# A change to a kernel

A Trainium2 kernel in Tile. Each change is traced through the code before it is run; then its result is given, and at the end why.

## The inputs

From the reference program:

~~~python
D_MODEL = 1024
BATCH = 1
SEQ = 2048
DEPTH = 1
N_META = 16
BLOCK = 128
PAD = BLOCK - N_META
HEAD_DIM = 64
SB_HEADS = 8
SB_WIDTH = SB_HEADS * HEAD_DIM
SWA_Q_HEADS = 16
SWA_KV_HEADS = 2
SWA_GROUP = SWA_Q_HEADS // SWA_KV_HEADS
SWA_WIDTH = SWA_Q_HEADS * HEAD_DIM
SWA_KV_WIDTH = SWA_KV_HEADS * HEAD_DIM
WINDOW = 128
ROPE_THETA = 10000.0
RMS_EPS = 1e-6
SPLITS = (SB_WIDTH, SB_WIDTH, SB_WIDTH, SWA_WIDTH, SWA_KV_WIDTH, SWA_KV_WIDTH, SB_WIDTH, SWA_WIDTH, D_MODEL, D_MODEL)
IN_COLS = sum(SPLITS)
kernel_name = "hybrid_stickbreak_swa_sink_gated"
_drawn_inputs = setup_inputs
def setup_inputs(seed: int = 0) -> dict:
    key = jax.random.key(seed)
    ks = jax.random.split(key, 10)
    f32 = jnp.float32
    x = jax.random.normal(ks[0], (BATCH, SEQ, D_MODEL), f32)
    meta_tokens = jax.random.normal(ks[1], (N_META, D_MODEL), f32)
    norm_gain = 1.0 + 0.02 * jax.random.normal(ks[2], (DEPTH, D_MODEL), f32)
    w_in = jax.random.normal(ks[3], (DEPTH, D_MODEL, IN_COLS), f32) * D_MODEL ** -0.5
    w_branch_sb = jax.random.normal(ks[4], (DEPTH, SB_WIDTH, D_MODEL), f32) * SB_WIDTH ** -0.5
    w_branch_swa = jax.random.normal(ks[5], (DEPTH, SWA_WIDTH, D_MODEL), f32) * SWA_WIDTH ** -0.5
    w_out = jax.random.normal(ks[6], (DEPTH, D_MODEL, D_MODEL), f32) * D_MODEL ** -0.5
    attn_sinks = jax.random.normal(ks[7], (DEPTH, SWA_Q_HEADS), f32)
    final_norm_gain = 1.0 + 0.02 * jax.random.normal(ks[8], (D_MODEL,), f32)
    return {"x": x, "meta_tokens": meta_tokens, "norm_gain": norm_gain, "w_in": w_in,
            "w_branch_sb": w_branch_sb, "w_branch_swa": w_branch_swa, "w_out": w_out,
            "attn_sinks": attn_sinks, "final_norm_gain": final_norm_gain}
def setup_inputs(seed=0):
    import zlib
    import numpy as np
    out = dict(_drawn_inputs(seed))
    spreads = {}
    factors = {'meta_tokens': 4.942, 'norm_gain': 8.0, 'attn_sinks': 8.0, 'final_norm_gain': 3.0}
    for name, (base, spread) in spreads.items():
        noise = np.random.default_rng([zlib.crc32(name.encode()), seed]).standard_normal(out[name].shape)
        drawn = base * np.exp(spread * noise) if base else spread * noise
        out[name] = __import__('jax').numpy.asarray(drawn.astype(out[name].dtype))
    for name, factor in factors.items():
        out[name] = (out[name] * factor).astype(out[name].dtype)
    return out
~~~

## The kernel

This version passes the check below. Parts that the changes do not touch are left out, as marked.

~~~python
from contextlib import ExitStack
import concourse.bass as bass
import concourse.tile as tile
from concourse import mybir
from concourse._compat import with_exitstack
F32 = mybir.dt.float32
F32R = mybir.dt.float32r
I32 = mybir.dt.int32
AF = mybir.ActivationFunctionType
ALU = mybir.AluOpType
AX = mybir.AxisListType
PSUM = bass.MemoryType.PSUM
DRAM = bass.MemoryType.DRAM
P = 128
D = 1024
KT = D // P
SEQ = 2048
NM = 16
GT = 512
RW = GT + NM
NB = SEQ // P
EPS = 1e-6
# ... lines 23 to 30 left out
AB = 6
QW = 6.0
C_SBQ, C_SBK, C_SBV, C_SWQ, C_SWK, C_SWV, C_SBZ, C_SWZ, C_GSB, C_GSW = (
# ... lines 34 to 37 left out
def tile_kernel(ctx, tc, x, xt, meta, metat, gain, w_in, w_sb, w_sw, w_out, sinks, fgain,
                cost, sint, ident_c, sel_c, out):
    nc = tc.nc
    V, A, G, T = nc.vector, nc.scalar, nc.gpsimd, nc.tensor
    def DMA(dst, src):
        nc.sync.dma_start(*(t.bitcast(F32) if t.dtype == F32R else t for t in (dst, src)))
    ctx.enter_context(tc.manual_schedule(engines={mybir.EngineType.PE}))
    cp = ctx.enter_context(tc.tile_pool(name="const", bufs=1, side="left"))
    dp = ctx.enter_context(tc.tile_pool(name="dram", bufs=1, space=DRAM))
    pp = ctx.enter_context(tc.tile_pool(name="ps", bufs=1, space=PSUM))
    def ps(tag):
        return pp.tile([P, 512], F32, tag=tag, name="ps_" + tag, bufs={"g": 2, "z": 2, "zm": 1, "t": 2, "o": 1}[tag])
# ... lines 50 to 71 left out
    vd = [[dram(f"vd{p}_{g}", [2, P, 4, P], F32R) for g in range(4)] for p in range(4)]
    zs = [[dram(f"zs{p}_{g}", [P, GT]) for g in range(4)] for p in range(4)]
    zw = [[dram(f"zw{p}_{g}", [P, GT]) for g in range(4)] for p in range(8)]
    gs = [[dram(f"gs{p}_{g}", [P, GT]) for g in range(4)] for p in range(8)]
    gw = [[dram(f"gw{p}_{g}", [P, GT]) for g in range(4)] for p in range(8)]
    od = [[dram(f"od{p}_{g}", [P, GT]) for g in range(4)] for p in range(4)]
    ow = [[dram(f"ow{p}_{g}", [P, GT]) for g in range(4)] for p in range(8)]
    ksv = dram("ksv", [P, 4, P], F32R)
    vsv = dram("vsv", [P, 2 * P], F32R)
    vsplit, hsplit = [False], [True]
    def split(h, l, src):
        if hsplit[0]:
            A.copy(h, src)
        else:
            G.tensor_scalar(h, src, 1.0, 1.0, op0=ALU.mult, op1=ALU.mult)
        (V if vsplit[0] else G).tensor_tensor(l, src, f32(h), op=ALU.subtract)
    def evac_split(h, l, acc, scale=1.0):
        A.activation(h, acc, AF.Copy, scale=scale)
        V.scalar_tensor_tensor(l, acc, scale, f32(h), op0=ALU.mult, op1=ALU.subtract)
    def rsqrt(r, ssq, pool):
        V.tensor_scalar(ssq, ssq, 1.0 / D, EPS, op0=ALU.mult, op1=ALU.add)
        A.activation(r, ssq, AF.Ln)
        A.activation(r, r, AF.Exp, scale=-0.5)
        t = pool.tile([P, 4], F32, tag="nwt", name="nwt", bufs=2)[:r.shape[0], :r.shape[1]]
        V.tensor_tensor(t, r, r, op=ALU.mult)
        V.tensor_tensor(t, t, ssq, op=ALU.mult)
        V.tensor_scalar(t, t, -0.5, 1.5, op0=ALU.mult, op1=ALU.add)
        V.tensor_tensor(r, r, t, op=ALU.mult)
    clock = [0.0]
    def weave(main, side, ratio, credit=0.0):
        for c in main:
            clock[0] += c
            credit = min(credit + c * ratio, 6.0)
            while credit > 0:
                n = next(side, None)
                if n is None:
                    credit = float("-inf")
                    break
                if n == 0:
                    credit = 0.0
                    break
                credit -= n
        return credit
    def chain(*gens):
        for g in gens:
            yield from g
    def drain(*gens):
        for _ in chain(*gens):
            pass
    wp = ctx.enter_context(tc.tile_pool(name="w", bufs=1, side="right"))
    kept = {}
    put_off, ready = [], {}
    def load(c0, w=w_in):
        raw = wp.tile([P, KT, P], F32, tag="raw", name="raw", bufs=2)[:, :w.shape[2], :]
        DMA(raw, w[c0 // P])
        return raw
    def weights(c0, w=w_in, raw=None):
        if c0 in ready:
            return ready.pop(c0)
        n = w.shape[2]
        wh, wl = (wp.tile([P, KT, P], F32R, tag=t, name=t, bufs=3)[:, :n, :] for t in ("wh", "wl"))
        key = w.name, c0
        if key in kept:
            for t, k in zip((wh, wl), kept.pop(key)):
                DMA(t, k)
            return wh, wl
        raw = load(c0, w) if raw is None else raw
        split(wh, wl, raw)
        kept[key] = [dram(f"{t}_{w.name}_{c0}", [P, n, P], F32R) for t in "hl"]
        for t, k in zip((wh, wl), kept[key]):
            if put_off is None:
                DMA(k, t)
            else:
                put_off.append((k, t))
        return wh, wl
    cst = ExitStack()
    def rings():
        lp = cst.enter_context(tc.tile_pool(name="cl", bufs=1, side="left"))
        return lambda dt=F32R: lp.tile([P, GT], dt, tag="L", name="ringl", bufs=32)
    def gated(src, zz, k, g, ring, stg):
# ... lines 152 to 154 left out
        V.tensor_tensor(a, a, b, op=ALU.mult)
        h, l = ring(), ring()
        A.copy(h, a)
        V.tensor_tensor(l, a, f32(h), op=ALU.subtract)
        return h, l
    def finish(ringl, osw, first):
        cp = cst.enter_context(tc.tile_pool(name="wb", bufs=1, side="right"))
        banks = iter(range(1 << 30))
        def bank():
            return ps("gzt"[next(banks) % 3])
        def ringr(dt=F32R):
            return cp.tile([P, GT], dt, tag="R", name="ringr", bufs=32)
        def small(tag, bufs):
            return cp.tile([P, GT], F32, tag=tag, name=tag, bufs=bufs)
        fg = cp.tile([P, D], F32, name="fg")
        DMA(fg, fgain.to_broadcast([P, D]))
        def project(acc, ws, ox):
            nk = len(ox)
            for k in range(nk):
                (wh, wl), (h, l) = ws, ox[k]
# ... lines 175 to 177 left out
        for half, groups in enumerate(halves):
            part, merged, wo = {}, {}, {}
            def out_weights(k, ch):
                raw = small("a", AB)
                DMA(raw, w_out[0, k * P:(k + 1) * P, ch * GT:(ch + 1) * GT])
                h, l = wo[k, ch] = ringr(), ringr()
                A.copy(h, raw)
                V.tensor_tensor(l, raw, f32(h), op=ALU.subtract)
# ... lines 186 to 188 left out
            for d, g in order:
                if d == 4 and g == groups[0]:
                    osb = {(k, g): gated(od, zs, k, g, ringr, lambda: small("a", AB)) for g in groups for k in range(4)}
                if d not in ws_of:
                    ws_of[d] = first if half == d == 0 else weights(d * P, w_sw)
                ws = ws_of[d]
                acc = bank()
                project(acc, ws, [osw[k, g] for k in range(8)])
                gt = small("gt", 3)
                DMA(gt, gw[d][g])
                part[d, g] = ringr(F32)
                V.tensor_tensor(part[d, g], acc, gt, op=ALU.mult)
            for d in range(8):
                ws = weights(d * P, w_sb)
                for g in groups:
                    acc = bank()
                    project(acc, ws, [osb[k, g] for k in range(4)])
                    gt = small("gt", 3)
                    DMA(gt, gs[d][g])
                    V.tensor_tensor(gt, acc, gt, op=ALU.mult)
                    V.tensor_tensor(gt, gt, part[d, g], op=ALU.add)
                    mh, ml = merged[d, g] = ringl(), ringl()
# ... lines 211 to 221 stand in the diff
                            row = g * GT + t * P
                            if ch == 0:
                                res[t] = cp.tile([P, D], F32, tag="xr", name="res", bufs=3)
                                DMA(res[t], x[row:row + P, :])
                            acc = bank()
                            ts = slice(t * P, (t + 1) * P)
                            for k in range(KT):
                                (mh, ml), (wh, wl) = merged[k, g], wo[k, ch]
                                T.matmul(acc, lhsT=mh[:, ts], rhs=wh, start=k == 0, stop=False)
                                T.matmul(acc, lhsT=mh[:, ts], rhs=wl, start=False, stop=False)
                                T.matmul(acc, lhsT=ml[:, ts], rhs=wh, start=False, stop=k == KT - 1)
                            r = res[t][:, cs]
                            V.tensor_tensor(r, acc, r, op=ALU.add)
                            sq = cp.tile([P, GT], mybir.dt.bfloat16, tag="a", name="sq", bufs=AB)
# ... lines 236 to 253 stand in the diff
            osw = osw2
    fst = ExitStack()
    xp = fst.enter_context(tc.tile_pool(name="x", bufs=1, side="right"))
    tp = fst.enter_context(tc.tile_pool(name="tmp", bufs=1, side="right"))
    xh, xl = {}, {}
    def tmp(dt=F32, rows=P):
        return tp.tile([rows, GT], dt, tag="tmp", name="tmp", bufs=7)
    def ring_x(dt=F32):
        return tp.tile([P, GT], dt, tag="xs", name="xs", bufs=XS)
    def sums():
        return tp.tile([P, 2, 4], F32, tag="ssq", name="ssq", bufs=2)
    def squares(src, rows, n):
        ssq = sums()
        for i in range(n):
            for f in range(2):
                t = ring_x()
# ... lines 270 to 278 stand in the diff
        acc = ps("t")
# ... lines 280 to 287 stand in the diff
        A.copy(rb, spread(rs, P, 4))
        return rb
    def x_tiles(key, n):
        xh[key] = xp.tile([P, KT, GT], F32R, tag=f"xh{n}", name="xh")
        xl[key] = xp.tile([P, KT, GT], F32R, tag=f"xl{n}", name="xl")
    def normal(g, k, t, rb):
        V.scalar_tensor_tensor(t, t, gn[:, k:k + 1], rb, op0=ALU.mult, op1=ALU.mult)
        A.copy(xh[g][:, k, :], t)
        yield
        V.tensor_tensor(xl[g][:, k, :], t, f32(xh[g][:, k, :]), op=ALU.subtract)
    def prep(g, rs):
        x_tiles(g, g % 2)
        rb = scale_rows(rs)
        for k in range(KT):
            t = ring_x()
            DMA(t, xt[g, k])
            drain(normal(g, k, t, rb))
    def prep_meta(rs):
        t = ring_x()[:, :KT * NM].rearrange("p (k t) -> p k t", k=KT)
        DMA(t, metat.rearrange("(k p) t -> p k t", p=P))
# ... lines 308 to 313 stand in the diff
        wh, wl = w
        for k in range(KT):
            T.matmul(acc, lhsT=wh[:, k, :], rhs=xh[g][:, k, :], start=k == 0, stop=False)
            T.matmul(acc, lhsT=wh[:, k, :], rhs=xl[g][:, k, :], start=False, stop=False)
            T.matmul(acc, lhsT=wl[:, k, :], rhs=xh[g][:, k, :], start=False, stop=k == KT - 1)
            if k < KT - 1 or pm is not None:
                yield 0.65
        if pm is not None:
            gemm_meta(pm, w)
    def gemm_meta(pm, w):
        for k in range(KT):
            for t in w:
                T.matmul(pm[:48, :P], lhsT=mx[:, k, :], rhs=t[:, k, :], start=k == 0 and t is w[0],
                         stop=k == KT - 1 and t is w[1])
    def meta_sum(pm):
        t = tp.tile([NM, P], F32, tag="ms", name="ms", bufs=2)
        A.copy(t, pm[32:48, :P])
        V.tensor_tensor(t, pm[0:NM, :P], t, op=ALU.add)
        return t
    def meta_cols(ms, bank="zm"):
# ... lines 334 to 341 stand in the diff
        yield 0.65
    def sb_k(p):
        def use(g, acc, ms):
            h, l = tmp(F32R), tmp(F32R)
            evac_split(h, l, acc)
            for i, t in enumerate((h, l)):
# ... lines 348 to 354 stand in the diff
                    for i, t in enumerate((h, l)):
                        DMA(kd[p][3][i][:, GT:], t)
                pending.append(later)
        return weights(C_SBK + p * P), use, True
    def sb_q(p):
        def use(g, acc, ms):
            h, l = tmp(F32R), tmp(F32R)
            evac_split(h, l, acc, 0.125)
            DMA(qd[p][g][0], h)
            DMA(qd[p][g][1], l)
        return weights(C_SBQ + p * P), use, False
    def to_rows(acc, hv, lv):
        t = tmp()
        A.copy(t, acc)
        def later():
            tr = ps("zm")
            for i in range(4):
                T.transpose(tr[:, i * P:(i + 1) * P], t[:, i * P:(i + 1) * P], ident)
            evac_split(hv, lv, tr.rearrange("p (b a d) -> p b a d", b=4, a=2))
        return later
    def meta_rows(ms, hv, lv):
# ... lines 376 to 391 stand in the diff
            A.copy(t, acc)
            V.tensor_tensor(d[:, :GT - 1], t[:, 1:], acc[:, :GT - 1], op=ALU.subtract)
            f0 = p % 2 * 8
            A.copy(vf[:, f0 + g % 2 * 4:f0 + g % 2 * 4 + 4], t.rearrange("p (b q) -> p b q", b=4)[:, :, 0])
            def join(nxt):
                V.tensor_tensor(d[:, GT - 1:], nxt, t[:, GT - 1:], op=ALU.subtract)
                if g % 2 == 0:
                    A.copy(vn[:, p:p + 1], t[:, 0:1])
            def rows():
                tr = ps("zm")
                for i in range(4):
                    T.transpose(tr[:, i * P:(i + 1) * P], d[:, i * P:(i + 1) * P], ident)
                vt = tp.tile([P, 4, 2, P], F32R, tag="vt", name="vt", bufs=1)
                evac_split(vt[:, :, :, 0:64], vt[:, :, :, 64:128], tr.rearrange("p (b a d) -> p b a d", b=4, a=2))
                DMA(vd[p][g].rearrange("a p b d -> p b a d"), vt)
            def firsts():
                tr = ps("zm")
                T.transpose(tr[:8, :P], vf[:, f0:f0 + 8], ident)
                vb = tmp(F32R)[:8, :2 * P].rearrange("p (a d) -> p a d", a=2)
                meta_rows(tr[:8, :P], vb[:, :, 0:64], vb[:, :, 64:128])
                DMA(vm[64 + 4 * g:72 + 4 * g, p], vb)
            def meta():
                mc = meta_cols(ms)
                m = tmp()
                mv, md = m[:, :NM + 1], m[:, 32:32 + NM]
                G.memset(mv[:, NM:], 0.0)
                A.copy(mv[:, :NM], mc)
                V.tensor_tensor(md, mv[:, 1:], mv[:, :NM], op=ALU.subtract)
                join(mv[:, 0:1])
                def turned():
                    tr = ps("t")
                    T.transpose(tr[:NM, :P], md, ident)
                    meta_rows(tr[:NM, :P], vm[0:NM, p, :, 0:64], vm[0:NM, p, :, 64:128])
                    A.copy(vm[32:32 + NM, p], f32(vm[0:NM, p]))
                    rows()
                soon.append(turned)
            if ms is None:
# ... lines 429 to 435 stand in the diff
            e = tmp()
            A.activation(e, acc, AF.Sigmoid)
            if silu:
                V.tensor_tensor(e, acc, e, op=ALU.mult)
            DMA(dst[g], e)
        return weights(c0), use, False
    def tiles_by_tile(makes, groups, meta=False):
        for mk in makes:
# ... lines 444 to 458 stand in the diff
        ct = sp.tile([P, 2 * GT], F32, name="ct")
        sn = sp.tile([P, 2 * GT], F32, name="sn")
        DMA(ct, cost[:, groups[0] * GT:(groups[0] + 2) * GT])
        DMA(sn, sint[:, groups[0] * GT:(groups[0] + 2) * GT])
        if half == 0:
            cm = sp.tile([P, NM], F32, name="cm")
            sm = sp.tile([P, NM], F32, name="sm")
            DMA(cm, cost[:, SEQ:])
            DMA(sm, sint[:, SEQ:])
            V.memset(f32(kk[:, :, 8 * P:]), 0.0)
            V.memset(f32(vv[:, 8]), 0.0)
        else:
            DMA(kk[:, :, 8 * P:], ksv)
            DMA(vv[:, 8].rearrange("p a d -> p (a d)"), vsv)
        def rope(acc, c, s, t, u, scale):
            for o in range(0, P, 64):
                A.activation(u[o:o + 32], acc[o + 32:o + 64], AF.Copy, scale=scale)
                A.activation(u[o + 32:o + 64], acc[o:o + 32], AF.Copy, scale=scale)
            V.scalar_tensor_tensor(t, acc, scale, c, op0=ALU.mult, op1=ALU.mult)
            V.tensor_tensor(u, u, s, op=ALU.mult)
            G.tensor_tensor(t, t, u, op=ALU.add)
        def put_k(t, c0, n):
            cs = slice(c0, c0 + n)
            for a in range(2):
                r = slice(64 * a, 64 * a + 64)
                o = slice(64 - 64 * a, 128 - 64 * a)
                for d in (r, o):
                    A.copy(kk[d, 2 * a, cs], t[r])
                for d in (r, o):
                    V.tensor_tensor(kk[d, 2 * a + 1, cs], t[r], f32(kk[r, 2 * a, cs]), op=ALU.subtract)
        def cols(n):
            return slice(n * GT, (n + 1) * GT)
        def sw_k():
            def use(g, acc, ms):
                n = g - groups[0]
                t = tmp()
                rope(acc, ct[:, cols(n)], sn[:, cols(n)], t, tmp(), 1.0)
                put_k(t, n * GT, GT)
                if ms is not None:
                    def later():
                        t, u = (tmp()[:, :NM] for _ in range(2))
                        rope(meta_cols(ms), cm, sm, t, u, 1.0)
                        put_k(t, 8 * P, NM)
                    pending.append(later)
            return weights(C_SWK), use, True
        def sw_v():
            def use(g, acc, ms):
                n = g - groups[0]
                rows = to_rows(acc, vv[:, 4 * n:4 * n + 4, :, 0:64], vv[:, 4 * n:4 * n + 4, :, 64:128])
                def later():
                    rows()
                    if ms is not None:
                        meta_rows(ms, vv[:NM, 8, :, 0:64], vv[:NM, 8, :, 64:128])
                    if half == 0 and n == 0:
                        DMA(ksv, kk[:, :, 0:P])
                        DMA(vsv, vv[:, 0].rearrange("p a d -> p (a d)"))
                pending.append(later)
            return weights(C_SWV), use, True
        qs = {}
        def sw_q(p):
            def use(g, acc, ms):
                n = g - groups[0]
                t = tmp()
                rope(acc, ct[:, cols(n)], sn[:, cols(n)], t, tmp(), 0.125)
                q = sp.tile([P, 2, GT], F32R, tag="q", name="q", bufs=QB)
                for a in range(2):
                    r = slice(64 * a, 64 * a + 64)
                    o = slice(64 - 64 * a, 128 - 64 * a)
                    A.copy(q[r, a, :], t[r])
                    V.tensor_tensor(q[o, a, :], t[r], f32(q[r, a, :]), op=ALU.subtract)
                qs[p, g] = q, clock[0] + QW
            return weights(C_SWQ + p * P), use, False
        def scores(s, g, i, st):
# ... lines 532 to 534 left out
            edge = half == 0 and blk == 7
# ... lines 536 to 538 left out
            for pr in range(2):
                acc = ps("z")
# ... lines 541 to 546 left out
                nk = NM if edge else P
                A.copy(sc[:, 2 * pr:2 * pr + 2, :nk], av[:, :, 1, :nk])
# ... lines 549 to 551 left out
            for hh in range(4):
                A.activation(sc[:, hh, :], sc[:, hh, :], AF.Exp, bias=nm[:, hh:hh + 1], accum_out=den[:, hh:hh + 1])
            V.reciprocal(den, den)
            V.tensor_tensor(sc[:, :, :P], sc[:, :, :P], den.unsqueeze(2).to_broadcast([P, 4, P]), op=ALU.mult)
            st["sc"] = sc
        dv = []
        def differences(b):
            w = tmp().rearrange("p (b a d) -> p b a d", b=2, a=2)
            V.tensor_tensor(w, f32(vv[:, b:b + 2]), f32(vv[:, b + 1:b + 3]), op=ALU.subtract)
            t = tmp()[:, :2 * P].rearrange("p (b a d) -> p b a d", b=2, a=2)
            V.tensor_tensor(t, w[:, :, :, 0:64], w[:, :, :, 64:], op=ALU.add)
            d = ring_x(F32R).rearrange("p (b a d) -> p b a d", b=2, a=2)
            A.copy(d[:, :, :, 0:64], t)
            V.tensor_tensor(d[:, :, :, 64:], t, f32(d[:, :, :, 0:64]), op=ALU.subtract)
            dv.extend([d[:, 0], d[:, 1]])
        def turn(s, g, i, st):
            tr = ps("t")
            for hh in range(4):
                T.transpose(tr[:, hh * P:(hh + 1) * P], st["sc"][:, hh, :P], ident)
            ph, pl, ch, cl = (sp.tile([P, 4, P], F32R, tag=t, name=t, bufs=1) for t in ("ph", "pl", "ch", "cl"))
            evac_split(ph, pl, tr.rearrange("p (a k) -> p a k", a=4))
            for full, cur in ((ph, ch), (pl, cl)):
                G.affine_select(out=cur, in_=f32(full), pattern=[[0, 4], [-1, P]],
                                compare_op=ALU.is_ge, fill=0.0, base=0, channel_multiplier=1)
            st["p"] = (ph, pl, ch, cl)
        def values(s, g, i, st):
# ... lines 578 to 581 left out
            o = ps("o")
            vc, vp = dv[blk][:, kv, :], vv[:, blk + 1, kv, :]
            ph, pl, ch, cl = (t.rearrange("p a k -> p (a k)") for t in st["p"])
            for j, (lv, rp) in enumerate(((vp, ph), (vp, pl), (vc, ch), (vc, cl))):
                T.matmul(o, lhsT=lv, rhs=rp, start=j == 0, stop=j == 3)
            t = tmp(rows=64)
            A.copy(t, o[64:128])
            ov = o[0:64].rearrange("p (b a q) -> p b a q", b=2, a=2)
            tv = t.rearrange("p (b a q) -> p b a q", b=2, a=2)
            for a in range(2):
                V.tensor_tensor(os_[0][64 * a:64 * a + 64, :, i * P:(i + 1) * P],
                                ov[:, :, a, :], tv[:, :, a, :], op=ALU.add)
# ... lines 594 to 616 left out
    def stick(groups, bp):
# ... lines 618 to 625 left out
        def load_kv(h, g):
# ... lines 627 to 630 left out
            for c in range(g, 4):
# ... lines 632 to 634 left out
                cs = slice(c0, c0 + GT + (NM if c == 3 else 0))
                DMA(kt[h][0:64, cs], kd[p][c][0][r])
                DMA(kt[h][64:128, cs], kd[p][c][1][r])
                v = vc[h, c] = bp.tile([P, 4, P], F32R, tag="v", name="vc", bufs=5)
                DMA(v, vd[p][c][a])
        def load_q(h, g):
            p, a = divmod(h, 2)
            r = slice(64 * a, 64 * a + 64)
            q1 = bp.tile([P, GT], F32R, tag="q1", name="q1", bufs=2)
            q2 = bp.tile([P, GT], F32R, tag="q2", name="q2", bufs=2)
# ... lines 645 to 649 left out
        def row(h, g, n, j):
# ... lines 651 to 657 left out
            end = b0 + nb == NB
            w = nb * P + (NM if end and nb < 4 else 0)
            k0 = (b0 - 4 * groups[0]) * P
            own = end and nb == 4
            z = ps("z")
            zm = ps("zm") if own else None
            for t, qt in enumerate(st["q"]):
                lq = qt[:, j * P:(j + 1) * P]
                T.matmul(z[:, :w], lhsT=lq, rhs=kt[h][:, k0:k0 + w], start=t == 0, stop=t == 1)
                if own:
                    T.matmul(zm[:, :NM], lhsT=lq, rhs=kt[h][:, k0 + w:k0 + w + NM], start=t == 0, stop=t == 1)
            r = bp.tile([P, RW], F32, tag="row", name="row", bufs=12)
            A.activation(r[:, :w], z[:, :w], AF.Sigmoid, scale=-1.0)
            if own:
                A.activation(r[:, w:w + NM], zm[:, :NM], AF.Sigmoid, scale=-1.0)
                w += NM
# ... lines 674 to 676 left out
            V.tensor_tensor_scan(r[:, :w], r[:, :w], r[:, :w], last[j] if n else 1.0, op0=ALU.mult, op1=ALU.min)
            last[j] = r[:, w - 1:w]
            rows_of[h, g, n, j] = r
        def turn(h, g, n, i):
            i = 3 - i if n == 0 else i
            nr = i + 1 if n == 0 else 4
            tr = ps("t")
# ... lines 684 to 687 left out
            wh = bp.tile([P, GT], F32R, tag="wh", name="wth", bufs=3)
            wl = bp.tile([P, GT], F32R, tag="wl", name="wtl", bufs=3)
            evac_split(wh[:, :m], wl[:, :m], tr[:, :m])
            av_todo.append((h, g, vc[h, g + n][:, i, :], wh[:, :m], wl[:, :m], n == 0 and i == 3, i == (0 if g == 3 else 3) and g + n == 3))
        def turn_meta(h, g):
            p, a = divmod(h, 2)
            tr = ps("zm")
            for j in range(4):
                T.transpose(tr[:NM, j * P:(j + 1) * P], rows_of[h, g, 3 - g, j][:, GT - P * j:GT - P * j + NM], ident)
            w = wm[g % 2]
            evac_split(w[0:NM], w[32:32 + NM], tr[:NM])
            av_todo.append((h, g, vm[:, p, a, :], w, None, False, False))
        def values():
            h, g, v, wh, wl, first, last = av_todo.pop(0)
            st = state[h, g]
            if first:
                st["o"] = ps("o")
            o = st["o"]
            n = wh.shape[1]
            for r in (wh, wl):
                if r is not None:
                    T.matmul(o[:, :n], lhsT=v, rhs=r, start=first and r is wh, stop=last and r is wl)
            if last:
                p, a = divmod(h, 2)
                t = tmp(rows=64)
                A.copy(t, o[64:128])
                V.tensor_tensor(t, o[0:64], t, op=ALU.add)
                DMA(od[p][g][64 * a:64 * a + 64], t)
            return 0.22 if wl is None else 0.43
        steps = [(h, g, n, j) for h in range(8) for g in reversed(groups) for n in range(4 - g) for j in range(4)]
        n = len(steps)
        turned = []
        for s in range(n + LT + 3):
            if s < n:
                row(*steps[s])
                yield 0.45
            t = s - LT
            if 0 <= t < n:
                if sum(steps[t][1:3]) == steps[t][3] == 3:
                    turn_meta(*steps[t][:2])
                    turned.append(s)
                    yield 0.43
                turn(*steps[t])
                turned.append(s)
                yield 0.43
            while av_todo and turned[0] < s - 1:
                del turned[0]
                yield values()
    sbt = [lambda p=p, f=f: f(p) for f, p in ((sb_k, 0), (sb_k, 1), (sb_q, 0), (sb_v, 0), (sb_v, 1), (sb_q, 1),
                                              (sb_k, 2), (sb_v, 2), (sb_q, 2), (sb_k, 3), (sb_v, 3), (sb_q, 3))]
    gts = ([lambda p=p: gate(C_SBZ + p * P, zs[p], True) for p in range(4)]
# ... lines 739 to 741 left out
    halves = ([2, 3], [0, 1])
    g0, g1 = halves[0]
    with (tc.tile_pool(name="start", bufs=1, side="left") as bp,
          tc.manual_schedule(engines={mybir.EngineType.DVE, mybir.EngineType.Activation, mybir.EngineType.SP})):
        hsplit[0] = vsplit[0] = True
        raws, accs, ms = [], {}, [None] * 3
        def unscaled(g, k, t):
            DMA(t, xt[g, k])
            uh, ul = xh["u", g][:, k, :], xl["u", g][:, k, :]
            A.activation(uh, t, AF.Copy, scale=gn[:, k:k + 1])
            V.scalar_tensor_tensor(ul, t, gn[:, k:k + 1], f32(uh), op0=ALU.mult, op1=ALU.subtract)
        def wide(g, i):
            t = bp.tile([P, D], F32, tag="row0", name="row0", bufs=3)
            DMA(t, x[g * GT + i * P:g * GT + (i + 1) * P, :])
            return t
        def square(t, ssq, i, f=0):
            A.activation(t, t, AF.Square, accum_out=ssq[:, f, i:i + 1])
        def products(g, n, tag):
            accs[g, n] = ps(tag)
            drain(gemm(accs[g, n], ts[n][0], ("u", g)))
        def meta_product(n):
            pm = ps("zm")
            gemm_meta(pm, ts[n][0])
            ms[n] = meta_sum(pm)
        def out_of(g, n, rb):
            t = tmp()
            V.tensor_tensor(t, accs[g, n], rb, op=ALU.mult)
            yield
            ts[n][1](g, t, ms[n] if g == g0 else None)
        def in_turns(*gens):
# ... lines 772 to 798 stand in the diff
        xl["u", g1] = bp.tile([P, KT, GT], F32R, tag="ul", name="ul")
# ... lines 800 to 848 stand in the diff
            vsplit[0] = True
            if not m:
# ... lines 851 to 871 stand in the diff
            drain(side)
            flush_all()
# ... lines 874 to 896 stand in the diff
                        A.preload_act_table_set("natural_log_exp_and_others")
                else:
                    drain(tiles_by_tile([mk], groups))
                for k, g in todo[:4]:
                    osw[k, g] = gated(ow, zw, k, g, ringl, tmp)
                del todo[:4]
            for k, g in todo:
                osw[k, g] = gated(ow, zw, k, g, ringl, tmp)
    first = weights(0, w_sw)
    fst.close()
    finish(ringl, osw, first)
    cst.close()
_OUT = (2048, 1024)
def kernel(**inputs):
    import numpy as np
    import concourse.bacc as bacc
    from concourse.bass_utils import run_bass_kernel_spmd
    a = {k: np.asarray(v) for k, v in inputs.items()}
    half = 32
    inv = np.power(10000.0, (-np.arange(half, dtype=np.float32) / np.float32(half)).astype(np.float64)).astype(np.float32)
    pos = np.arange(SEQ + NM - 1, -1, -1, dtype=np.float32)
# ... lines 918 to 922 left out
    arrays = {
        "x": a["x"][0, ::-1],
        "xt": a["x"][0, ::-1].reshape(4, GT, KT, P).transpose(0, 2, 3, 1),
        "meta": a["meta_tokens"][::-1],
# ... lines 927 to 941 left out
    args = [nc.dram_tensor(f"in_{k}", v.shape, mybir.dt.from_np(v.dtype), kind="ExternalInput").ap()
            for k, v in arrays.items()]
    args.append(nc.dram_tensor("out_0", _OUT, F32, kind="ExternalOutput").ap())
# ... lines 945 to 948 left out
~~~

## The check

Each version is built for the chip and then run in the instruction-level simulator with its race detector on. The run must end, and the outputs must be finite and agree with the reference within bounds. A version can fail by a data race, a semaphore race, a deadlock, NaN or inf, wrong values, a read of memory that it has not written, or a refusal by the build. The simulator fills memory that was never written with NaN and refuses most reads of bytes that still belong to an earlier tile. Tile gives a tile its slot at its first write; tiles of one tag take their slots in the order in which the code first writes them, while other ready work may be reordered; a deadlock over slots is found when the kernel is built.

## Change 1, to the kernel above

~~~diff
--- before.py
+++ after.py
@@ -211,11 +211,10 @@
                     A.copy(mh, gt)
                     V.tensor_tensor(ml, gt, f32(mh), op=ALU.subtract)
                 out_weights(d, 0)
-            for k in range(KT):
-                out_weights(k, 1)
             for g in groups:
                 for t0 in range(0, 4, 2):
                     res, ssq = {}, {}
+                    end = (half, g, t0) == (1, groups[1], 2)
                     for ch in range(2):
                         cs = slice(ch * GT, (ch + 1) * GT)
                         for t in (t0, t0 + 1):
@@ -236,18 +235,38 @@
                             if ch == 0:
                                 ssq[t] = cp.tile([P, 2], F32, tag="ssq", name="ssq2", bufs=4)
                             A.activation(sq, r, AF.Square, accum_out=ssq[t][:, ch:ch + 1])
+                            if end and t == 3:
+                                V.tensor_tensor(r, r, fg[:, cs], op=ALU.mult)
+                                if ch == 0:
+                                    s0 = cp.tile([P, 1], F32, tag="rs", name="rs2", bufs=4)
+                                    V.tensor_scalar(s0, ssq[t][:, 0:1], 1.0 / D, EPS, op0=ALU.mult, op1=ALU.add)
+                        if (g, t0, ch) == (groups[0], 0, 0):
+                            for k in range(KT):
+                                out_weights(k, 1)
                     for t in (t0, t0 + 1):
                         row = g * GT + t * P
+                        if end and t == 3:
+                            s1 = ssq[t][:, 1:2]
+                            rs, u = (cp.tile([P, 1], F32, tag="rs", name="rs2", bufs=4) for _ in range(2))
+                            A.activation(rs, s1, AF.Ln, bias=s0, scale=1.0 / D)
+                            A.activation(rs, rs, AF.Exp, scale=-0.5)
+                            V.tensor_scalar(u, s1, 1.0 / D, s0, op0=ALU.mult, op1=ALU.add)
+                            V.scalar_tensor_tensor(u, rs, rs, u, op0=ALU.mult, op1=ALU.mult)
+                            V.tensor_scalar(u, u, -0.5, 1.5, op0=ALU.mult, op1=ALU.add)
+                            a, b = (res[t][:, ch * GT:(ch + 1) * GT] for ch in range(2))
+                            A.activation(a, a, AF.Copy, scale=rs)
+                            V.tensor_scalar(b, b, rs, u, op0=ALU.mult, op1=ALU.mult)
+                            DMA(out[row:row + P, GT:], b)
+                            A.activation(a, a, AF.Copy, scale=u)
+                            DMA(out[row:row + P, :GT], a)
+                            continue
                         V.tensor_tensor(ssq[t][:, 0:1], ssq[t][:, 0:1], ssq[t][:, 1:2], op=ALU.add)
                         rs = cp.tile([P, 1], F32, tag="rs", name="rs2", bufs=4)
                         rsqrt(rs, ssq[t][:, 0:1], cp)
                         for ch in range(2):
                             cs = slice(ch * GT, (ch + 1) * GT)
                             V.scalar_tensor_tensor(res[t][:, cs], res[t][:, cs], rs, fg[:, cs], op0=ALU.mult, op1=ALU.mult)
-                            if (half, g, t) == (1, groups[1], 3):
-                                DMA(out[row:row + P, cs], res[t][:, cs])
-                        if (half, g, t) != (1, groups[1], 3):
-                            DMA(out[row:row + P, :], res[t])
+                        DMA(out[row:row + P, :], res[t])
                 if half == 0:
                     g2 = halves[1][g - groups[0]]
                     osw2.update({(k, g2): gated(ow, zw, k, g2, ringl, lambda: small("a", AB)) for k in range(8)})
@@ -270,9 +289,9 @@
                 DMA(t[:rows], src[i * rows:(i + 1) * rows, f * GT:(f + 1) * GT])
                 A.activation(t[:rows], t[:rows], AF.Square, accum_out=ssq[:rows, f, i:i + 1])
         return ssq
-    def scales(ssq, rows, n):
+    def scales(ssq, rows, n, tag="rs"):
         V.tensor_tensor(ssq[:rows, 0, :n], ssq[:rows, 0, :n], ssq[:rows, 1, :n], op=ALU.add)
-        rs = tp.tile([P, 4], F32, tag="rs", name="rs", bufs=2)
+        rs = tp.tile([P, 4], F32, tag=tag, name="rs", bufs=2)
         rsqrt(rs[:rows, :n], ssq[:rows, 0, :n], tp)
         return rs
     def spread(rs, rows, n):
@@ -280,8 +299,8 @@
         for i in range(n):
             T.transpose(acc[:, i * rows:(i + 1) * rows], rs[:rows, i:i + 1].to_broadcast([rows, P]), ident[:rows, :rows])
         return acc[:, :n * rows]
-    def group_scales(g):
-        return scales(squares(x[g * GT:(g + 1) * GT, :], P, 4), P, 4)
+    def group_scales(g, tag="rs"):
+        return scales(squares(x[g * GT:(g + 1) * GT, :], P, 4), P, 4, tag)
     def scale_rows(rs, rb=None):
         if rb is None:
             rb = tp.tile([P, GT], F32, tag="rb", name="rb", bufs=1)
@@ -308,6 +327,7 @@
         rows = spread(rs, NM, 1)
         V.tensor_tensor(t, t, gn.unsqueeze(2).to_broadcast([P, KT, NM]), op=ALU.mult)
         V.tensor_tensor(t, t, rows.unsqueeze(1).to_broadcast([P, KT, NM]), op=ALU.mult)
+        yield
         A.copy(mx[:, :, 0:NM], t)
         V.tensor_tensor(mx[:, :, 32:], t, f32(mx[:, :, 0:NM]), op=ALU.subtract)
     def gemm(acc, w, g, pm=None):
@@ -334,8 +354,8 @@
         tr = ps(bank)
         T.transpose(tr[:, :NM], ms, ident[:NM, :NM])
         return tr[:, :NM]
-    def col_tile(w, g, use, first=False):
-        acc = ps("g")
+    def col_tile(w, g, use, first=False, bank="g"):
+        acc = ps(bank)
         pm = ps("zm") if first else None
         yield from gemm(acc, w, g, pm)
         use(g, acc, None if pm is None else meta_sum(pm))
@@ -348,7 +368,7 @@
                 DMA(kd[p][g][i][:, :GT], t)
             if ms is not None:
                 def later():
-                    mc = meta_cols(ms, "zm" if p != 1 else "t")
+                    mc = meta_cols(ms, "t" if p < 2 else "zm")
                     h, l = tmp(F32R)[:, :NM], tmp(F32R)[:, :NM]
                     A.copy(h, mc)
                     V.tensor_tensor(l, mc, f32(h), op=ALU.subtract)
@@ -376,16 +396,16 @@
         mv = ms.rearrange("p (a d) -> p a d", a=2)
         A.copy(hv, mv)
         V.tensor_tensor(lv, mv, f32(hv), op=ALU.subtract)
-    pending, soon = [], []
+    pending, soon, late = [], [], []
     def flush(queue):
         todo = queue[:]
         del queue[:]
         for f in todo:
             f()
     def flush_all():
-        while soon or pending:
-            flush(soon)
-            flush(pending)
+        while soon or late or pending:
+            for queue in (soon, late, pending):
+                flush(queue)
     def sb_v(p):
         def use(g, acc, ms):
             t, d = tmp(), tmp()
@@ -429,7 +449,7 @@
                 join(vn[:, p:p + 1] if g % 2 else vf[:, f0 + 4:f0 + 5])
             pending.append(rows if ms is None else meta)
             if g % 2 == 0:
-                pending.append(lambda: soon.append(firsts))
+                pending.append(lambda: late.append(firsts))
         return weights(C_SBV + p * P), use, "back"
     def gate(c0, dst, silu):
         def use(g, acc, ms):
@@ -444,15 +464,15 @@
             w, use, wants = mk()
             for n, g in enumerate(reversed(groups) if wants == "back" else groups):
                 yield from lagged(col_tile(w, g, use, meta and wants and n == 0))
-    def by_group(ts, groups, meta=False):
-        for n, g in enumerate(groups):
+    def by_group(ts, groups, meta=False, bank="g"):
+        for g in groups:
             for w, use, wants in ts:
-                yield from lagged(col_tile(w, g, use, meta and wants and n == 0))
+                yield from lagged(col_tile(w, g, use, meta, bank))
     def lagged(gen):
         for n, c in enumerate(gen):
             yield c
-            if n in (1, 6):
-                flush(soon if n == 1 else pending)
+            if n in (2, 4, 6):
+                flush({2: soon, 4: late, 6: pending}[n])
     def window(half, groups, sp):
         kk = sp.tile([P, 4, 9 * P], F32R, name="kk")
         vv = sp.tile([P, 9, 2, P], F32R, name="vv")
@@ -772,27 +792,30 @@
             live = list(gens)
             while live:
                 live = [i for i in live if next(i, i) is not i]
+        ssq0, ssq1 = sums(), sums()
+        for t in (ssq0, ssq1):
+            V.memset(t, 0.0)
         ts = [sbt[0]()]
         x_tiles(("u", g0), 1)
         for k in range(KT):
             raws.append(bp.tile([P, GT], F32, tag="raw0", name="raw0", bufs=KT))
             unscaled(g0, k, raws[k])
-        ts.extend([sbt[2](), sbt[1]()])
-        rsm = scales(squares(meta, NM, 1), NM, 1)
+        ts.append(sbt[2]())
+        ssm = squares(meta, NM, 1)
+        ts.append(sbt[1]())
         products(g0, 0, "g")
         products(g0, 1, "g")
-        prep_meta(rsm)
-        ssq0, ssq1 = sums(), sums()
-        for t in (ssq0, ssq1):
-            V.memset(t, 0.0)
-        rows = [wide(g0, i) for i in range(3)]
-        for i, t in enumerate(rows):
-            square(t, ssq0, i)
-        rows = [ring_x() for _ in range(2)]
-        for f, t in enumerate(rows):
-            DMA(t, x[g0 * GT + 3 * P:g0 * GT + 4 * P, f * GT:(f + 1) * GT])
-        for f, t in enumerate(rows):
-            square(t, ssq0, 3, f)
+        metas = prep_meta(scales(ssm, NM, 1))
+        next(metas)
+        def blocks(g):
+            r = slice(g * GT + 3 * P, (g + 1) * GT)
+            ts = [(wide(g, i), i, 0) for i in range(3)] + [(ring_x(), 3, f) for f in range(2)]
+            for t, i, f in ts[3:]:
+                DMA(t, x[r, f * GT:(f + 1) * GT])
+            return ts
+        for t, i, f in blocks(g0):
+            square(t, ssq0, i, f)
+        drain(metas)
         rs = scales(ssq0, P, 4)
         products(g0, 2, "z")
         xh["u", g1] = bp.tile([P, KT, GT], F32R, tag="uh", name="uh")
@@ -800,49 +823,46 @@
         for k in range(KT):
             if k == 2:
                 rb0 = scale_rows(rs, bp.tile([P, GT], F32, tag="rb0", name="rb0"))
-            unscaled(g1, k, bp.tile([P, GT], F32, tag="raw1", name="raw1", bufs=4))
+            unscaled(g1, k, bp.tile([P, GT], F32, tag="raw1", name="raw1", bufs=4) if k < 4 else tmp())
         products(g1, 0, "z")
         x_tiles(g0, 0)
-        rows = [wide(g1, i) for i in range(3)]
+        todo = blocks(g1)
         raw2 = [load(c) for c in (C_SWK, C_SWV)]
-        for k, t in put_off[:2]:
+        for k, t in put_off:
             DMA(k, t)
+        del put_off[:]
         for k in range(0, KT, 2):
+            if k == 6:
+                hsplit[0] = False
+                ready.update({c: weights(c, raw=raw) for c, raw in zip((C_SWK, C_SWV), raw2)})
             in_turns(*(normal(g0, j, raws[j], rb0) for j in (k, k + 1)))
             if k == 2:
                 meta_product(0)
-            if k:
-                square(rows[k // 2 - 1], ssq1, k // 2 - 1)
-        t = wide(g1, 3)
-        for k, t_ in put_off[2:]:
-            DMA(k, t_)
-        del put_off[:]
-        square(t, ssq1, 3)
+            for t, i, f in todo[:2]:
+                square(t, ssq1, i, f)
+            del todo[:2]
         products(g1, 1, "o")
+        rs = scales(ssq1, P, 4)
         meta_product(2)
-        hsplit[0] = False
-        ready.update({c: weights(c, raw=raw) for c, raw in zip((C_SWK, C_SWV), raw2)})
         new = [ring_x() for _ in range(4)]
         for k, t in enumerate(new):
             DMA(t, xt[g1, k])
-        in_turns(*(out_of(g0, n, rb0) for n in range(2)))
-        rs = scales(ssq1, P, 4)
         products(g1, 2, "t")
         rb1 = scale_rows(rs)
+        in_turns(*(out_of(g0, n, rb0) for n in range(3)))
+        x_tiles(g1, 1)
+        for k in range(4, KT):
+            new.append(ring_x())
+            DMA(new[k], xt[g1, k])
+        for k in range(0, KT, 2):
+            in_turns(*(normal(g1, j, new[j], rb1) for j in (k, k + 1)))
         for k, t in put_off:
             DMA(k, t)
-        x_tiles(g1, 1)
-        in_turns(out_of(g0, 2, rb0), normal(g1, 0, new[0], rb1))
-        for k in range(1, KT):
-            if k >= 4:
-                new.append(ring_x())
-                DMA(new[k], xt[g1, k])
-        in_turns(*(normal(g1, j, new[j], rb1) for j in (1, 2)))
-        in_turns(*(normal(g1, j, new[j], rb1) for j in (3, 4)))
-        in_turns(*(normal(g1, j, new[j], rb1) for j in (5, 6, 7)))
     put_off = None
     for n in range(3):
         drain(out_of(g1, n, rb1))
+    held = pending[:]
+    del pending[:]
     for half, groups in enumerate(halves):
         with tc.tile_pool(name=f"swa{half}", bufs=1, side="left") as sp:
             m = half == 0
@@ -851,21 +871,23 @@
                 ts = [mk() for mk in sbt[:3]]
                 rs = rs1
             if not m:
-                drain(by_group(ts[:2], groups[:1]))
                 prep(groups[1], rs)
-                drain(by_group(ts[2:], groups[:1]), by_group(ts, groups[1:]))
+                drain(by_group(ts, groups[:1]), by_group(ts, groups[1:]))
             if m:
                 late_consts()
             sw_k, sw_v, sw_q, attend, ending = window(half, groups, sp)
             q = [[lambda p=p: sw_q(p) for p in (2 * s, 2 * s + 1)] for s in range(4)]
             steps = [(s, g) for s in range(4) for g in groups]
             if m:
-                drain(by_group([sw_k(), sw_v()], groups, m))
+                ws = [sw_k(), sw_v()]
+                drain(by_group(ws, groups[:1]))
+                pending.extend(held)
+                drain(by_group(ws, groups[1:], True, "z"))
             else:
                 drain(tiles_by_tile([sw_k, sw_v], groups))
             drain(tiles_by_tile(q[0], groups[:1]), tiles_by_tile(sbt[3:4], groups, m))
             main = chain(*[chain(tiles_by_tile(q[s], [g]), tiles_by_tile(sbt[3 + j:4 + j], groups, m))
-                           for j, (s, g) in enumerate(steps) if j], tiles_by_tile([sbt[11], *gts[:2]], groups, m))
+                           for j, (s, g) in enumerate(steps) if j], tiles_by_tile([sbt[11], *gts[:3]], groups, m))
             side = attend()
             weave(main, side, 4 * 2.15 / 20.8 * SR)
             ending.append(1)
@@ -874,23 +896,25 @@
         with tc.tile_pool(name=f"sb{half}", bufs=1, side="left") as bp:
             vsplit[0] = False
             side = stick(groups, bp)
-            drain(tiles_by_tile(gts[2:3], groups))
+            drain(tiles_by_tile(gts[3:4], groups))
+            rest = 25 if half == 0 else 23
+            cost_sb = 8 * sum(4 * (4 - g) for g in groups) * 1.31 + 16 * 0.75
+            ratio = cost_sb / ((rest - 4) * 10.4)
+            left = weave(tiles_by_tile(gts[4:14], groups), side, ratio)
             if half == 0:
                 rs0, rs1 = (group_scales(g) for g in halves[1])
-            n_mid = 22 if half == 0 else 20
-            cost_sb = 8 * sum(4 * (4 - g) for g in groups) * 1.31 + 16 * 0.75
-            weave(tiles_by_tile(gts[3:3 + n_mid], groups), side, cost_sb / (n_mid * 10.4))
+            weave(tiles_by_tile(gts[14:rest], groups), side, ratio, left)
             drain(side)
         if half == 0:
-            ts = [mk() for mk in gts[3 + n_mid:]]
+            ts = [mk() for mk in gts[rest:]]
             drain(by_group(ts, groups[:1]), by_group(ts[:1], groups[1:]))
             prep(halves[1][0], rs0)
             drain(by_group(ts[1:], groups[1:]))
         else:
             ringl = rings()
             osw = {}
-            todo = [(k, g) for k in range(8) for g in halves[0]]
-            for mk in gts[3 + n_mid:]:
+            todo = [(k, g) for g in halves[0] for k in range(8)]
+            for mk in gts[rest:]:
                 if mk is gts[-1]:
                     with tc.manual_schedule(engines={mybir.EngineType.Activation}):
                         drain(tiles_by_tile([mk], groups))
~~~

### Trace

1. The diff, hunk by hunk.
 - finish: `out_weights(k, 1)` moves behind the first row block's ch 0 half. The last block (`end and t == 3`) gets its own norm: tags "rs", "xr" and `fg`.
 - `scales` and `group_scales` gain a `tag` argument, default "rs", pool `tp`.
 - prep_meta becomes a generator with a `yield` before the `mx` writes.
 - col_tile and by_group take `bank`; sb_k's meta_cols uses "t" for p < 2.
 - A third queue `late` is added. Flushes are at n = 2, 4, 6.
 - Start phase: `ssq0, ssq1 = sums(), sums()` and their memsets move to the front. The meta squares are split from their scales. `blocks(g)` loads rows with three `wide` tiles and two `ring_x` tiles. raw1 uses `tmp()` for k >= 4. Weights, scales and products are reordered.
 - `held` carries pending closures into the window phase.
 - Main loop: gate counts, weave ratio, `todo` order.

2. finish, `out_weights` move. For g = groups[0], t0 = 0, ch = 0, the matmuls read `wo[k, 0]`, written by `out_weights(d, 0)` in the d loop. After that half, `(g, t0, ch) == (groups[0], 0, 0)` holds once per half and writes `wo[k, 1]` for eight k. The first read of `wo[k, 1]` is at ch = 1. Tag "R" has 32 slots: 8 x 2 for ch 0 and 8 x 2 for ch 1 make 32, and the earlier R users (osb, part) have had their last reads in the d loop. This closes.

3. finish, tail norm. At end, t = 3: ch 0 multiplies r by `fg` after `A.activation(sq, r, AF.Square, ...)`, which read the unscaled r, so the sum of squares is unscaled. `s0 = ssq[:,0]/D + EPS`. Then rs = exp(-0.5 ln(s1/D + s0)), u = s1/D + s0, u = rs*rs*u, u = 1.5 - 0.5u. a becomes a*rs then a*u; b becomes b*rs*u. That is the same Newton step as `rsqrt`. Tag "rs" with 4 slots holds s0, rs, u and the t = 2 scale: four. s0 is first written in the ch loop, before the others, and the t = 2 tile follows; nothing exceeds four. The [P,1] operands are in SBUF. This closes.

4. prep_meta as a generator. `metas = prep_meta(...)`, `next(metas)` runs to the yield, `drain(metas)` writes `mx`. `meta_product(0)` comes later and reads `mx`, so the bytes are written first. Its `spread` uses bank "t", two slots, read on DVE before the yield. Closed.

5. Start phase, tag "ssq". The lines are `return tp.tile([P, 2, 4], F32, tag="ssq", name="ssq", bufs=2)`, which no hunk alters. The new order of the tiles of this tag:
 - tile 1, ssq0: first write `V.memset(t, 0.0)`.
 - tile 2, ssq1: first write, the second memset.
 - tile 3, ssm: `ssm = squares(meta, NM, 1)` calls `ssq = sums()`, and its first write is `A.activation(t[:rows], t[:rows], AF.Square, accum_out=ssq[:rows, f, i:i + 1])`.
 Can a slot be free for tile 3?

6. Last uses of the first two. ssq0 is accumulated by `square(t, ssq0, i, f)` and read in `rs = scales(ssq0, P, 4)`. ssq1 is accumulated in the `todo` loop in the normal passes and read by `rs = scales(ssq1, P, 4)` after `products(g0... )` and `products(g1, 1, "o")`. Both come in the code after `squares(meta, NM, 1)`. So slots 0 and 1 are both held when tile 3 asks.

7. Could reordering let tile 3 wait until ssq0 is released? The whole phase is under `tc.manual_schedule(engines={DVE, Activation, SP})`, with PE manual for the kernel, so these engines keep the code's order. On Activation, the meta Square comes before the five `square(t, ssq0, i, f)`. Tile 3's Square needs the release of ssq0. The release needs the DVE ops of `scales(ssq0)`. Those need the Squares into ssq0, which sit behind the meta Square on the Activation queue; the Trainium skill's ScalarE and VectorE queues are strict FIFO. The DVE side closes a cycle as well: `scales(ssm, NM, 1)` stands before `scales(ssq0, P, 4)` on DVE and needs ssm.

8. Could the third tile take a slot ahead of the memsets? The memsets stand before `ts = [sbt[0]()]` on DVE and have no inputs. Tiles of one tag are first written in the code's order, so tile 3 cannot go before tiles 1 and 2. In the older order the meta tile was created and fully read by `scales(squares(meta, NM, 1), NM, 1)` before ssq0 and ssq1 existed, so at most two were live. Now three are live over two slots.

9. Is ssm perhaps drawn from another pool or tag? The added `tag` parameter goes only to the "rs" tile inside scales, and `squares` still begins with `ssq = sums()`. The cycle stands.

10. Remaining places. Tag "rs", bufs 2: meta rs is last read in spread before the yield; ssq0's rs is read by `scale_rows` at k == 2; ssq1's rs comes after. At most two live. "row0", bufs 3: `blocks(g0)` squares all of its tiles before `blocks(g1)` is created, so three slots suffice. raw0 with KT slots is unchanged. Banks: products use g, g, z, z, o, t; `meta_product(2)` uses zm; `rb1` takes the second "t" bank, and the accumulators are read later by out_of in either group. No tile there needs a third "t" bank before a release. `tmp()` as raw1 for k = 4..7 takes four of 7 slots and each is read at once.

11. `held`: closures of the g0 and g1 use calls hold `ms` and "vf"/"t" data; whether the tmp tiles they keep (t and d of sb_v would be two each) fit seven slots matters only where sb_v is among them, but ts holds sb_k, sb_q, sb_k, whose `later` keeps only `ms`. The "ms" tag has two slots: ms[0] and ms[2] are held, and the next meta_sum comes at the end of sw_k's gemm in groups[1:]. `pending.extend(held)` stands before that pass and the n == 6 flush in its first tile, ahead of that meta_sum, releases both. Closed.

12. Weighing. The finish tail, the moved weights and the bank changes hold up. The "ssq" tag has three live tiles on two slots with in-order Activation and DVE, and this is met on every schedule near the start of the kernel, when slots are assigned at build. The forecast is a deadlock over slots.

Verdict before the run: it deadlocks (chance of passing: 4 in 100).

### Result

The version deadlocked.

~~~text
DeadlockException: Deadlock detected!
Tile xs_446 (needed by I-448, InstDMACopy from kernel.py::43) is waiting for a slot of tag 'xs' (without tag= or offset=, a tile's tag is its name) of pool 'tmp' (bufs=4); all of that tag's slots are held by xs_359, xs_362, xs_433, xs_445.
Tile ssq_358 (needed by I-361, InstActivation from kernel.py::290) is waiting for a slot of tag 'ssq' (without tag= or offset=, a tile's tag is its name) of pool 'tmp' (bufs=2); all of that tag's slots are held by ssq_304, ssq_305.
If the tiles on a line above must be live at the same time, raise bufs= for their tag or give some of them another tag.
  line 969, in kernel: with tile.TileContext(nc, schedule_with_timeline_sim=True) as tc:
~~~

## Trying a fix

Steps 5 to 8 found this: ssq_304 and ssq_305 are `ssq0` and `ssq1`, and ssq_358 is the meta tile, first written at I-361. Of the xs tiles, xs_359 and xs_362 are likely the two meta Square inputs, so the wait of xs_446 follows from the same block. One early holder has to come later.

~~~diff
--- before.py
+++ after.py
@@ -793,7 +793,6 @@
             while live:
                 live = [i for i in live if next(i, i) is not i]
-        ssq0, ssq1 = sums(), sums()
-        for t in (ssq0, ssq1):
-            V.memset(t, 0.0)
+        ssq0 = sums()
+        V.memset(ssq0, 0.0)
         ts = [sbt[0]()]
         x_tiles(("u", g0), 1)
@@ -808,4 +807,6 @@
         metas = prep_meta(scales(ssm, NM, 1))
         next(metas)
+        ssq1 = sums()
+        V.memset(ssq1, 0.0)
         def blocks(g):
             r = slice(g * GT + 3 * P, (g + 1) * GT)
~~~

`ssq0` and the meta tile take the two slots. `ssq1` takes the meta tile's slot, whose readers in `scales(ssm, NM, 1)` all stand before its memset, and its first Square comes much later. No memory is added, which `bufs=3` would have done. The xs slots then free in order. A second fault may be hidden: the `ready` weights at k == 6 need two of three weight slots, released only once `products(g1, 1, "o")` has run; PE does not wait for DVE there. Chance of passing: 79 in 100.

The patched version passed the check.

The pass confirms that moving `ssq1` behind `next(metas)` ends both waits; no run tested other hunks alone, and the patched version was not run on a chip. It cures the fault but gives up the early clearing of `ssq1`. "One early holder has to come later" is too strong: a third slot or another tag would also end the wait of ssq_358. "released only once" is false for `ts[0]`'s weight tiles, last read by `meta_product(0)` at k == 2.

## Why change 1 failed

The check's text gives the rule: a tile takes its slot at its first write, and tiles of one tag are first written in code order. A tile can therefore have no slot whose release stands behind its own first write on an engine held to that order.

Before the change, `rsm = scales(squares(meta, NM, 1), NM, 1)` had read the meta sums before `ssq0` and `ssq1` were written, so two slots sufficed.

On a chip. The build stops while the instructions are being ordered, so no program exists and nothing reaches a chip.

The trace in hindsight. The forecast was right, by the real cause, and steps 5 to 8 decided it.

Step 11 is false in "closures of the g0 and g1 use calls hold `ms`". `out_of` passes `ms[n] if g == g0 else None`, and `sb_k` appends `later` only under `if ms is not None`, so g1 adds no closure. The two held come from n = 0 and n = 2 for g0.

Step 10 left the "xs" tag uncounted, where the message shows a second wait. The pass of the patched version, which only moves `ssq1` and its memset, bears out that no second deadlock lay in "xs", "rs", "row0", the banks or `held`.

To carry over. When a change moves the first write or the last use of a tile, count the live tiles of its tag from first write to last use (read or write), including those that a helper such as `squares` creates inside, and compare the count with `bufs`. A count above `bufs` only delays the next tile where a slot can be released without it; it deadlocks where every release depends on work that must come after that tile's first write, as the code's order on Activation and DVE made it here.
